# A change to a kernel

A Trainium2 kernel in raw Bass. Each change is traced through the code before it is run; then its result is given, and at the end why.

## The inputs

From the reference program:

~~~python
D_MODEL = 1024
BATCH = 1
SEQ = 512
DEPTH = 2
GRID_W = 64
CTX_LEN = 256
FOUR_GROUPS = 4
FOUR_GC = D_MODEL // 8
FOUR_WIDTH = FOUR_GROUPS * FOUR_GC
NA_HEADS = 8
NA_HEAD_DIM = D_MODEL // 16
NA_WIDTH = NA_HEADS * NA_HEAD_DIM
NA_WIN_ROWS = 8
NA_WIN_COLS = 16
POOL_SIZES = (2, 4, 8, 16)
POOL_GC = D_MODEL // len(POOL_SIZES)
MLP_HIDDEN = 4 * D_MODEL
N_MOD = 6
RMS_EPS = 1e-6
N_EVEN = (DEPTH + 1) // 2
N_ODD = DEPTH // 2
DEPTH_2 = 1
ATTN_HEAD_DIM = 64
ATTN_Q_HEADS = 16
ATTN_KV_HEADS = 2
ATTN_GROUP = ATTN_Q_HEADS // ATTN_KV_HEADS
ATTN_WIDTH = ATTN_Q_HEADS * ATTN_HEAD_DIM
ATTN_KV_WIDTH = ATTN_KV_HEADS * ATTN_HEAD_DIM
WINDOW = 128
ATTN_BLOCK = 128
HGRN_EXPAND = 128
HGRN_HEADS = D_MODEL // HGRN_EXPAND
HGRN_K = HGRN_EXPAND
HGRN_V = D_MODEL // HGRN_HEADS
HGRN_KEY_WIDTH = HGRN_HEADS * HGRN_K
HGRN_WIDTH = HGRN_HEADS * HGRN_V
CHUNK = 64
FFN_HIDDEN = -(-(8 * D_MODEL) // (3 * 256)) * 256
EPS = 1e-6
NEG_INF = -1e30
IN_WIDTH = sum(IN_SPLITS)
def setup_inputs(seed=0):
    out = dict(first_inputs(seed))
    for name, value in second_inputs(seed + 1).items():
        if name != "x":
            out[name + "_2"] = value
    return out
def setup_inputs(seed=0):
    import zlib
    import numpy as np
    out = dict(_drawn_inputs(seed))
    spreads = {}
    factors = {'norm1_g': 5.946,
     'q_norm_g': 8.0,
     'k_norm_g': 8.0,
     'rpb': 8.0,
     'norm_mix_g_2': 4.952,
     'b_in_2': 8.0,
     'attn_sinks_2': 58.927,
     'hgrn_lb_logits_2': 8.0,
     'hgrn_norm_g_2': 8.0,
     'norm_ffn_g_2': 3.247}
    for name, (base, spread) in spreads.items():
        noise = np.random.default_rng([zlib.crc32(name.encode()), seed]).standard_normal(out[name].shape)
        drawn = base * np.exp(spread * noise) if base else spread * noise
        out[name] = __import__('jax').numpy.asarray(drawn.astype(out[name].dtype))
    for name, factor in factors.items():
        out[name] = (out[name] * factor).astype(out[name].dtype)
    return out
~~~

## The kernel

This version passes the check below. Parts that the changes do not touch are left out, as marked.

~~~python
from contextlib import ExitStack
import numpy as np
import concourse.bass as bass
from concourse import mybir
F32 = mybir.dt.float32
F32R = mybir.dt.float32r
ALU = mybir.AluOpType
ACT = mybir.ActivationFunctionType
AX_X = mybir.AxisListType.X
P = 128
D = 1024
KC = D // P
S = 512
L = 256
BC = 256
EPS = 1e-6
NEG = -1e30
SQ0 = 2
KB = 1024
NH, DH = 8, 64
ROWS, COLS, WIN = 8, 64, 32
QT, QC = 4, 16
W0 = [0, 8, 24, 32]
TOFF = [16, 8, 8, 0]
TMASK = [0, 1, 1, 2]
FG = 4
RAW = 4
PLAN = [("v", 2), ("k", 2), ("q", 2), ("f", 2), ("wout", 4), ("mlp0", 32), ("pool", 4), ("mlp1", 32),
# ... lines 29 to 33 left out
BLOCKS = _at
NORM = {"x": 0, "ctx": 1, "mlp0": 2, "pool": 3, "mlp1": 4, "mix2": 5, "ffn": 6, "final": 7}
H_FROM = {"mlp0": FIRST["wout"], "pool": FIRST["mlp0"] + 28, "mix2": FIRST["mlp1"] + 28,
          "ffn": FIRST["wout2"], "final": FIRST["ffn"] + 30}
MOD0, MOD1 = 16, 24
C_ID, C_OND, C_ONH, C_ONE, C_EPS, C_EPSQ, C_ONV, C_END = 0, 128, 256, 384, 385, 386, 387, 515
V_G1, V_G2, V_QG, V_KG, V_MIX, V_FFN, V_FIN, V_PS, V_HG, V_BQ, V_BK, V_BGA, V_BGB, V_BHQ, V_BHF, V_BHG, V_LB, V_SINK, V_END = (
    0, 16, 32, 33, 34, 42, 50, 58, 66, 74, 82, 83, 91, 99, 107, 115, 123, 139, 155)
HG_HEADS = 8
def build_program(nc, t):
    es = ExitStack()
    with es:
        def sem(name):
            return es.enter_context(nc.semaphore(name))
        base = 16512
        def at(name, shape, dt, offset):
            return nc.alloc_sbuf_tensor_at(name, shape, dt, offset=base + offset)
# ... lines 51 to 57 left out
        con = at("con", [P, C_END + 5], F32, o); o += 2080
        vec = at("vec", [P, V_END + 5], F32, o); o += 640
        bmod = at("bmod", [P, 96], F32, o); o += 384
        modc = at("modc", [P, 96], F32, o); o += 384
        modx = at("modx", [P, 16], F32, o); o += 64
        gm = at("gm", [P, 6, KC], F32, o); o += 192
        lbs = at("lbs", [P, 3, KC], F32, o); o += 96
        csil = at("csil", [P, KC, 2], F32, o); o += 64
        craw = at("craw", [P, KC, 2], F32, o); o += 64
        stat = at("stat", [P, 20, 2], F32, o); o += 160
        rc = at("rc", [P, 2, 4], F32, o); o += 32
        A = (o + 31) // 32 * 32
        modf = at("modf", [P, 8, KC, BC], F32, A)
        ctxT = at("ctxT", [P, KC, L], F32, A + 64 * KB)
        modrow = at("modrow", [2, 2048], F32, A + 72 * KB)
        qT = at("qT", [P, 4, S], F32, A)
        kT = at("kT", [P, 4, S], F32, A + 8 * KB)
        kcT = at("kcT", [P, 4, L], F32, A + 16 * KB)
        vc = at("vc", [P, 2, S], F32, A + 20 * KB)
        fT = at("fT", [P, 4, S], F32, A + 24 * KB)
        vnat = at("vnat", [P, 4, S], F32, A + 24 * KB)
# ... lines 79 to 91 left out
        sq = at("sq", [P, 2, S], F32, A + 80 * KB)
        tt = at("tt", [P, 2, S], F32, A + 84 * KB)
# ... lines 94 to 139 left out
        bank = [nc.alloc_psum_tensor(f"bank{i}", [P, S], F32) for i in range(8)]
# ... lines 141 to 147 left out
        macc, mcol_full, mcol_used = sem("macc"), sem("mcol_full"), sem("mcol_used")
        csil_ready, modrow_full, modrow_copied, mod0_full, mod0_ready = (
            sem("csil_ready"), sem("modrow_full"), sem("modrow_copied"), sem("mod0_full"), sem("mod0_ready"))
        sq_ready, sq_added, sum_full, root_ready, rstd_ready, diag_ready, rms_full = (
            sem("sq_ready"), sem("sq_added"), sem("sum_full"), sem("root_ready"), sem("rstd_ready"), sem("diag_ready"), sem("rms_full"))
        t_ready, uhi_ready, ulo_ready = sem("t_ready"), sem("uhi_ready"), sem("ulo_ready")
        gain_ready = sem("gain_ready")
        ctx_full, ctx_free = sem("ctx_full"), sem("ctx_free")
        v_copied, vwin_in, tab_in, dft_in, w4_in = (
            sem("v_copied"), sem("vwin_in"), sem("tab_in"), sem("dft_in"), sem("w4_in"))
        hsq_ready, hsum_full, hroot_ready, hrstd_ready, hn_done = (
            sem("hsq_ready"), sem("hsum_full"), sem("hroot_ready"), sem("hrstd_ready"), sem("hn_done"))
        f_copied, cw_full, cw_ready, y_full, y_ready, four_full, four_hi, four_lo = (
            sem("f_copied"), sem("cw_full"), sem("cw_ready"), sem("y_full"), sem("y_ready"),
            sem("four_full"), sem("four_hi"), sem("four_lo"))
        tm_zero, tm_half, tm_ready, s_full, smax, nmax, p_exp, p_recip, p_norm = (
            sem("tm_zero"), sem("tm_half"), sem("tm_ready"), sem("s_full"), sem("smax"), sem("nmax"),
            sem("p_exp"), sem("p_recip"), sem("p_norm"))
        pt_full, pt_copied, o_full, o_hi, o_lo = sem("pt_full"), sem("pt_copied"), sem("o_full"), sem("o_hi"), sem("o_lo")
        square_ready, a_hi, a_lo = sem("square_ready"), sem("a_hi"), sem("a_lo")
        band_in, yp_full, yp_free = sem("band_in"), sem("yp_full"), sem("yp_free")
# ... lines 169 to 180 left out
            sem("osq_ready"), sem("osum_full"), sem("oroot_ready"), sem("orstd_ready"), sem("on_ready"), sem("on_gated"), sem("yh_ready"))
        y_hi, y_lo, m_hi, m_lo = sem("y_hi"), sem("y_lo"), sem("m_hi"), sem("m_lo")
        gs_ready, gz_ready, zv_ready, z_hi, z_lo, out_ready = (
            sem("gs_ready"), sem("gz_ready"), sem("zv_ready"), sem("z_hi"), sem("z_lo"), sem("out_ready"))
        out_done = sem("out_done")
        S2_BANKS = [(4, 5), (0, 1)]
        ITEMS2 = [(c, n) for c in range(KC) for n in range(4)]
        ident = con[:, C_ID:C_ID + P]
        ones_d = con[:, C_OND:C_OND + P]
        ones_h = con[:, C_ONH:C_ONH + P]
        ones_v = con[:, C_ONV:C_ONV + P]
        one_col = con[:, C_ONE:C_ONE + 1]
        eps_col = con[:, C_EPS:C_EPS + 1]
        epsq_col = con[:, C_EPSQ:C_EPSQ + 1]
        PROJ = 8
        def f32(x):
            return x.bitcast(F32)
        def mod(layer, j, k):
            return modc[:, 48 * layer + 8 * j + k:48 * layer + 8 * j + k + 1]
        def bank_of(b, half):
            return 2 * (b % 2) + half
        def used(b, q=0, per=0):
            return b // 2 + (per // 2) * q if per else b // 2
        def count(b, q=0, per=0):
            return b + per * q if per else b
        def chunks_of(b, per=0):
            return 2 if not per and FIRST["pool"] <= b < FIRST["pool"] + 4 else KC
        def wait_block(eng, b, q=0, per=0):
            eng.wait_ge(bank_full[bank_of(b, 1)], used(b, q, per) + 1)
        HN = [("k", 0), ("k", 1), ("kc", 0), ("k", 2), ("k", 3), ("q", 0), ("q", 1), ("q", 2), ("q", 3), ("kc", 1)]
        HN_AFTER = {(3, -1): 0, (3, 0): 1, (3, 1): 2, (4, 0): 3, (4, 1): 4, (5, 0): 5, (5, 1): 6, (6, 0): 7, (6, 1): 8, (7, 0): 9}
        def hn_place(i):
            kind, m = HN[i]
            if kind == "kc":
                return bank[4 + m][:, :], ctx_free, kcT[:, 2 * m:2 * m + 2, :].rearrange("p a n -> p (a n)")
            b = {"k": 2, "q": 4}[kind] + m // 2
            return bank[bank_of(b, m % 2)][:, :], bank_free[bank_of(b, m % 2)], (kT if kind == "k" else qT)[:, m, :]
        def hn_wait(eng, i):
            kind, m = HN[i]
            if kind == "kc":
                eng.wait_ge(ctx_full, 3 + m)
            else:
                b = {"k": 2, "q": 4}[kind] + m // 2
                eng.wait_ge(bank_full[bank_of(b, m % 2)], used(b) + 1)
        def hn_wait_done(eng, i):
            kind, m = HN[i]
            if kind == "kc":
                eng.wait_ge(ctx_free, 3 + m)
            else:
                b = {"k": 2, "q": 4}[kind] + m // 2
                eng.wait_ge(bank_free[bank_of(b, m % 2)], used(b) + 1)
        def norm_sqs(name):
            return sqs0 if name in ("x", "ctx") else sqs1
        def norm_banks(name):
            return (bank[2], bank[3]) if name == "x" else (bank[6], bank[7])
        def mod_summed(eng, m, q=0, per=0):
            eng.wait_ge(macc, 8 * (m + 1) + 8 * per * q if per else 8 * (m + 1))
        def h_wait(eng, name, k):
            if name in ("x", "ctx"):
                if k == 0:
                    eng.wait_ge(x_in if name == "x" else ctx_in, 16)
                return
            if name == "mlp1":
                eng.wait_ge(yp_free, k + 1)
                return
            b = H_FROM[name] + k // 2
            eng.wait_ge(bank_free[bank_of(b, k % 2)], used(b) + 1)
        def qf_block(n):
            return FIRST["hgrn"] + 2 * n
        def v_block(n):
            return FIRST["hgrn"] + 4 * (n // 2) + 1
        def g_block(n):
            return FIRST["hgrn"] + 4 * (n // 2) + 3
        def periods(heads_after):
            return range(HG_HEADS + heads_after)
        def is_head(n):
            return 0 <= n < HG_HEADS
        ITEMS = [(hp, q, e) for hp in range(4) for q in range(QT) for e in range(2)]
        def by_column(x, lo, n):
            return x.rearrange("p (r c) -> p r c", c=COLS)[:, :, lo:lo + n]
        block = es.enter_context(nc.Block())
        @block.sync
        def _(sp):
            def load(b, src, q=0, per=0, nk=KC):
                if per or b >= RAW:
                    sp.wait_ge(split_hi, count(b - RAW + 1, q, per))
                    sp.wait_ge(split_lo, count(b - RAW + 1, q, per))
                sp.dma_start(raw[:, b % RAW, 0:nk, :], src).then_inc(raw_full[b % RAW], 16)
            def load_mod(m, q=0, per=0):
                if m < 2 and not per:
                    sp.wait_ge(modrow_full, 8)
                else:
                    mod_summed(sp, m - 2, q, per)
                sp.dma_start(mraw[:, m % 2], t["w_modr"][count(m, q, per)]).then_inc(mraw_full[m % 2], 16)
            sp.dma_start(craw[:], t["c_cols"]).then_inc(c_in, 16)
            sp.dma_start(con[:, 0:C_END], t["consts"]).then_inc(const_in, 16)
            sp.dma_start(vec[:, 0:V_END], t["vecs"]).then_inc(const_in, 16)
            sp.dma_start(bmod[:], t["b_mod"]).then_inc(const_in, 16)
            sp.dma_start(modf[:, 0], t["w_modf"][0]).then_inc(modf_in[0], 16)
# ... lines 280 to 343 left out
            for dst, src in ((cm, "cm"), (cmask, "cmask"), (bhrow, "bhrow")):
                sp.dma_start(dst[:], t[src]).then_inc(hg_in, 16)
            b0 = FIRST["hgrn"]
            with sp.Fori(0, 4) as q:
# ... lines 348 to 365 left out
        def _(act):
            def split(b, q=0, per=0):
                s = b % RAW
                act.wait_ge(raw_full[s], 16 * (b // RAW + 1) + 16 * (per // RAW) * q if per else 16 * (b // RAW + 1))
                if per or b >= 2:
                    act.wait_ge(bank_full[bank_of(b, 1)], used(b, q, per))
                if 2 <= b < 4:
                    act.wait_ge(ctx_full, b - 1)
                nk = chunks_of(b, per)
                act.activation(wh[:, b % 2, 0:nk], raw[:, s, 0:nk], ACT.Copy).then_inc(split_hi, 1)
            def squares(name, src, ks, n=S):
                i = NORM[name]
                for k in ks:
                    h_wait(act, name, k)
                    if k >= 2:
                        act.wait_ge(sq_added, 6 * i + max(k - 2, 1))
                    elif i:
                        act.wait_ge(sum_full, i)
                    act.activation(sq[:, k % 2, 0:n], src[:, k, :], ACT.Square).then_inc(sq_ready, 1)
            def root(name, n=S):
                i = NORM[name]
                act.wait_ge(sum_full, i + 1)
                act.activation(rc[:, 0, 0:n // P], norm_banks(name)[0][:, 0:n // P], ACT.Sqrt, bias=eps_col).then_inc(root_ready, 1)
            def highs(name, shift, hi, n=S):
                i = NORM[name]
                for k in range(KC):
                    act.wait_ge(t_ready, 8 * i + k + 1)
                    if shift is None:
                        ins = act.activation(hi[:, k, :], tt[:, k % 2, 0:n], ACT.Copy)
                    else:
                        ins = act.activation(hi[:, k, :], tt[:, k % 2, 0:n], ACT.Identity, bias=shift(k))
                    ins.then_inc(uhi_ready, 1)
# ... lines 398 to 404 left out
            squares("ctx", ctxT, range(KC), L)
            split(1)
            root("ctx", L)
            highs("ctx", lambda k: modx[:, k:k + 1], uch, L)
            def hn_square(i):
                hn_wait(act, i)
                if i >= 2:
                    act.wait_ge(hsum_full, i - 1)
                act.activation(sq[:, i % 2], hn_place(i)[0], ACT.Square).then_inc(hsq_ready, 1)
            def hn_root(i):
                act.wait_ge(hsum_full, i + 1)
                if i >= 2:
                    hn_wait_done(act, i - 2)
                if HN[i][0] == "q":
                    act.activation(tt[:, i % 2], bank[6][:], ACT.Sqrt, bias=epsq_col, scale=float(DH)).then_inc(hroot_ready, 1)
                else:
                    act.activation(tt[:, i % 2], bank[6][:], ACT.Sqrt, bias=eps_col).then_inc(hroot_ready, 1)
            for b in range(8):
                if b:
                    split(b + 1)
                if b in (1, 2):
                    act.wait_ge(ctx_full, b)
                    act.activation(vc[:, :, BC * (b - 1):BC * b], bank[3 + b][:].rearrange("p (a n) -> p a n", a=2), ACT.Copy).then_inc(ctx_free, 1)
                if b == 2:
                    hn_square(0)
                    hn_square(1)
                for half in range(2):
                    for at_ in ((b, -1), (b - 1, 1)) if half == 0 else ((b, 0),):
                        if at_ in HN_AFTER:
                            i = HN_AFTER[at_]
                            hn_root(i)
                            if i + 2 < len(HN):
                                hn_square(i + 2)
                    bi = bank_of(b, half)
                    if b < 2:
                        act.wait_ge(bank_full[bi], used(b) + 1)
                        act.activation(vnat[:, 2 * half:2 * half + 2, BC * b:BC * b + BC],
                                       bank[bi][:].rearrange("p (a n) -> p a n", a=2), ACT.Copy).then_inc(bank_free[bi], 1)
                    if b >= 6:
                        act.wait_ge(bank_full[bi], used(b) + 1)
                        if b == 6 and half == 0:
                            act.wait_ge(vwin_in, 16 * 32)
                        act.activation(fT[:, 2 * (b - 6) + half, :], bank[bi][:], ACT.Copy).then_inc(bank_free[bi], 1)
            for g in range(FG):
                act.wait_ge(y_full, 2 * g + 1)
                if g:
                    act.wait_ge(four_full, g)
                act.activation(ysb[:, 0:2, :], bank[6][:].rearrange("p (a n) -> p a n", a=2), ACT.Copy).then_inc(y_ready, 1)
                act.wait_ge(y_full, 2 * g + 2)
                act.activation(ysb[:, 2:4, :], bank[7][:].rearrange("p (a n) -> p a n", a=2), ACT.Copy).then_inc(y_ready, 1)
                act.wait_ge(four_full, g + 1)
                act.activation(uh[:, g, :], bank[4 + g % 2][:], ACT.Copy).then_inc(four_hi, 1)
            def exp(i):
                act.wait_ge(nmax, i + 1)
                act.activation(sc[:, i % 2], sc[:, i % 2], ACT.Exp, bias=stat[:, 1, i % 2:i % 2 + 1],
                               accum_out=stat[:, 2, i % 2:i % 2 + 1]).then_inc(p_exp, 1)
            def copy_pt(i):
                act.wait_ge(pt_full, i + 1)
                if i >= 2:
                    act.wait_ge(o_full, i - 1)
                act.activation(pT[:, i % 2], bank[6 + i % 2][:], ACT.Copy).then_inc(pt_copied, 1)
            def o_high(hp):
                act.wait_ge(o_full, 8 * hp + 8)
                act.activation(uh[:, 4 + hp, :].rearrange("p (r w c) -> p w r c", r=ROWS, c=QC),
                               bank[2 + hp % 2][:].rearrange("p (w r c) -> p w r c", r=ROWS, c=QC), ACT.Copy).then_inc(o_hi, 1)
            for i in range(len(ITEMS) + 3):
                if i >= 3:
# ... lines 472 to 506 left out
            for g in range(FG):
                split(b0 + g + 1)
                for half in range(2):
                    bi = bank_of(b0 + g, half)
                    act.wait_ge(bank_full[bi], used(b0 + g) + 1)
                    act.activation(zt[:, g, 2 * half:2 * half + 2, :], bank[bi][:].rearrange("p (a n) -> p a n", a=2), ACT.Copy).then_inc(bank_free[bi], 1)
            squares("mlp1", h, range(KC))
            root("mlp1")
# ... lines 515 to 527 left out
            def exp2(i):
                act.wait_ge(sink_ready, i + 1)
                act.activation(stat[:, 6 + 10 * (i % 2), :], stat[:, 5 + 10 * (i % 2), :], ACT.Exp).then_inc(p2_exp, 1)
                for e in range(2):
                    x = sc2[:, i % 2, 256 * e:256 * e + 256]
                    act.activation(x, x, ACT.Exp, bias=stat[:, 4 + 10 * (i % 2), e:e + 1], accum_out=stat[:, 7 + 10 * (i % 2), e:e + 1]).then_inc(p2_exp, 1)
            def copy_pt2(i):
                act.wait_ge(pt2_full, i + 1)
                if i >= 2:
                    act.wait_ge(o2_full, i - 1)
                act.activation(pT2[:, i % 2], bank[6 + i % 2][:], ACT.Copy).then_inc(pt2_copied, 1)
            def o2_high(c):
                act.wait_ge(o2_full, 4 * c + 4)
                act.activation(ah[:, c, :], bank[2 + c % 2][:], ACT.Copy).then_inc(o2_hi, 1)
# ... lines 542 to 562 left out
            def head_exps(n):
                act.wait_ge(cum_full, n + 1)
                if n:
                    act.wait_ge(st_done, 7 * n)
                for e, (src, sgn) in enumerate(((5, 1.0), (5, -1.0), (6, 1.0), (7, 1.0))):
                    act.activation(ex[:, e], bank[src][:], ACT.Exp, scale=sgn).then_inc(ex_done, 1)
            def head_gate(n):
                b, half = g_block(n), n % 2
                act.wait_ge(bank_full[bank_of(b, half)], used(b) + 1)
                if n >= 2:
                    act.wait_ge(yh_ready, n - 1)
                act.activation(hg[:, n % 2], bank[bank_of(b, half)][:], ACT.Sigmoid, bias=vec[:, V_BHG + n:V_BHG + n + 1]).then_inc(bank_free[bank_of(b, half)], 1)
            def head_q(n):
                b = qf_block(n)
                act.wait_ge(bank_full[bank_of(b, 0)], used(b) + 1)
                if n:
                    act.wait_ge(bank_free[bank_of(b - 2, 0)], used(b - 2) + 1)
                act.activation(sgm[:], bank[bank_of(b, 0)][:], ACT.Sigmoid, bias=vec[:, V_BHQ + n:V_BHQ + n + 1]).then_inc(q_sig, 1)
            def head_turned(n):
                act.wait_ge(krt_full, n + 1)
                if n:
                    act.wait_ge(upd_full, n)
                act.activation(krt[:].rearrange("p a n -> p (a n)"), bank[4][:], ACT.Copy).then_inc(krt_copied, 1)
            def head_f(n):
                b = qf_block(n)
                bi = bank_of(b, 1)
                act.wait_ge(bank_full[bi], used(b) + 1)
                if n:
                    act.wait_ge(lft_full, n)
                act.activation(lf[:], bank[bi][:], ACT.Sigmoid, bias=vec[:, V_BHF + n:V_BHF + n + 1]).then_inc(f_sig, 1)
                if n >= 2:
                    act.wait_ge(kr_done, n - 1)
                act.activation(hk[:, n % 2], bank[bi][:], ACT.Sigmoid, bias=lbs[:, 2, n:n + 1], scale=-1.0).then_inc(bank_free[bi], 1)
            def head_lft(n):
                act.wait_ge(lft_full, n + 1)
                act.activation(lft[:].rearrange("p a n -> p (a n)"), bank[4][:], ACT.Copy).then_inc(lft_copied, 1)
            def head_log(n):
                act.wait_ge(f_lin, n + 1)
                act.activation(lf[:], lf[:], ACT.Ln).then_inc(f_log, 1)
            def head_norm(n):
                act.wait_ge(oh_full, n + 1)
                act.activation(osq[:], bank[5][:], ACT.Square).then_inc(osq_ready, 1)
                act.wait_ge(osum_full, n + 1)
                if n:
                    act.wait_ge(yh_ready, n)
                act.activation(ort[:], bank[4][:], ACT.Sqrt, bias=eps_col).then_inc(oroot_ready, 1)
# ... lines 609 to 648 left out
            def gate_units(j, n, q=0, per=0, n_per=0):
                for half in range(2):
                    b = b0 + j
                    bi = bank_of(b, half)
                    act.wait_ge(bank_full[bi], used(b, q, per) + 1)
                    act.wait_ge(gz_ready, SQ0 + (n + half - 1 + n_per * q if per else n + half - 1))
                    act.activation(gs[:, half], bank[bi][:], ACT.Sigmoid).then_inc(gs_ready, 1)
# ... lines 656 to 671 left out
            def split(b, q=0, per=0):
                pool.wait_ge(split_hi, count(b, q, per) + 1)
                nk = chunks_of(b, per)
                pool.tensor_tensor(wl[:, b % 2, 0:nk], raw[:, b % RAW, 0:nk], f32(wh[:, b % 2, 0:nk]), ALU.subtract).then_inc(split_lo, 1)
# ... lines 676 to 708 left out
            def mlp(layer, after):
                def group(q, last=False):
                    for j in range(8):
                        split(FIRST[f"mlp{layer}"] + j + 1, q, 8)
                        if last and j > 4:
                            add_squares(after, (2 * (j - 5), 2 * (j - 5) + 1))
                with pool.Fori(0, 3) as q:
                    group(q)
                group(3, True)
                add_squares(after, (6,))
# ... lines 719 to 744 left out
        def _(pe):
            def passes(out, ah_, al_, bh, bl, first, last):
                pe.matmul(out, ah_, bh, start=first, stop=False)
                pe.matmul(out, ah_, bl, start=False, stop=False)
                return pe.matmul(out, al_, bh, start=False, stop=last)
# ... lines 750 to 764 left out
            def normed(name):
                return lambda k: pe.wait_ge(ulo_ready, 8 * NORM[name] + k + 1)
            def product_by_token(b, first=0, nk=KC, ready=None):
                pe.wait_ge(split_lo, b + 1)
                for half in range(2):
                    bi = bank_of(b, half)
                    if b >= 2:
                        pe.wait_ge(bank_free[bi], used(b))
                    for a in range(2):
                        tok = slice(P * (2 * half + a), P * (2 * half + a) + P)
                        for k in range(nk):
                            if ready and half == 0 and a == 0:
                                ready(first + k)
                            last = passes(bank[bi][:, BC * a:BC * a + BC], uh[:, first + k, tok], ul[:, first + k, tok], wh[:, b % 2, k, :], wl[:, b % 2, k, :], k == 0, k == nk - 1)
                    last.then_inc(bank_full[bi], 1)
            def norm_sum(name, n=S):
                i, (sums_, rms) = NORM[name], norm_banks(name)
                pe.wait_ge(sq_added, 6 * i + 6)
                for a in range(n // P):
                    pe.matmul(sums_[:, a:a + 1], norm_sqs(name)[:, P * a:P * a + P], ones_d[:, 0:1], start=(a == 0), stop=False, skip_group_check=True)
                pe.wait_ge(sq_ready, 8 * i + 8)
                for a in range(n // P):
                    last = pe.matmul(sums_[:, a:a + 1], sq[:, 1, P * a:P * a + P], ones_d[:, 0:1], start=False, stop=(a == n // P - 1), skip_group_check=True)
                last.then_inc(sum_full, 1)
                pe.wait_ge(diag_ready, i + 1)
                pe.matmul(rms[:, 0:n], ones_d, diag[:, 0:n // P, :].rearrange("p a n -> p (a n)"), start=True, stop=True).then_inc(rms_full, 1)
            def mod_columns(m, q=0, per=0):
                if per or m:
                    pe.wait_ge(mcol_used, count(m, q, per))
                mod_summed(pe, m, q, per)
                for a in range(2):
                    last = pe.matmul(bank[7][:, a:a + 1], acc[:, m % 2, P * a:P * a + P], one_col, start=True, stop=True)
                last.then_inc(mcol_full, 1)
# ... lines 798 to 804 left out
                    last = pe.matmul(bank[4 + i // 2][0:2, BC * (i % 2):BC * (i % 2) + BC], csil[:, k, :], modf[:, i, k, :], start=(k == 0), stop=(k == KC - 1))
                last.then_inc(modrow_full, 1)
            for j in range(16):
                if j % 4 == 0:
                    pe.wait_ge(modrow_copied, j // 4 + 1)
                last = pe.matmul(bank[0][:, 2 * j:2 * j + 2], modrow[0:2, P * j:P * j + P], ident[0:2, 0:2], start=True, stop=True)
            last.then_inc(mod0_full, 1)
            def head_sum(i):
                pe.wait_ge(hsq_ready, i + 1)
                if i:
                    pe.wait_ge(hroot_ready, i)
                pe.matmul(bank[6][:], ones_h, sq[:, i % 2], start=True, stop=True).then_inc(hsum_full, 1)
            product_by_token(0, ready=normed("x"))
            norm_sum("ctx", L)
            product_by_token(1)
            pe.wait_ge(ulo_ready, 16)
            def beside(b):
                def after(half):
                    if (b, half) in HN_AFTER:
                        head_sum(HN_AFTER[b, half])
                    if half == 0:
                        mod_columns(b - 1)
                return after
            for b in range(2):
                for a in range(2):
                    tok = slice(P * a, P * a + P)
                    for k in range(KC):
                        last = passes(bank[4 + b][:, BC * a:BC * a + BC], uch[:, k, tok], ucl[:, k, tok], wh[:, b % 2, k, :], wl[:, b % 2, k, :], k == 0, k == KC - 1)
                last.then_inc(ctx_full, 1)
            mod_columns(0)
            for b in range(2, 8):
                pe.wait_ge(split_lo, b + 1)
                if b < 4:
                    pe.wait_ge(ctx_free, b - 1)
                    for half in range(2):
                        w = slice(P * half, P * half + P)
                        for k in range(KC):
                            last = passes(bank[2 + b][:, L * half:L * half + L], wh[:, b % 2, k, w], wl[:, b % 2, k, w], uch[:, k, :], ucl[:, k, :], k == 0, k == KC - 1)
                    last.then_inc(ctx_full, 1)
                    beside(b)(-1)
                product(b, uh, ul, after=beside(b))
            mod_columns(PROJ - 1)
            pe.wait_ge(w4_in, 32)
            pe.wait_ge(ctx_free, 4)
            for g in range(FG):
                for a in range(2):
                    last = pe.matmul(bank[4 + g // 2][:, 2 * P * (g % 2) + P * a:2 * P * (g % 2) + P * a + P], cs[:, P * a:P * a + P], w4[:, g, :], start=True, stop=True)
                if g % 2:
                    last.then_inc(cw_full, 1)
            def fourier_y(g):
                if g == 0:
                    pe.wait_ge(bank_free[bank_of(7, 0)], used(7) + 1)
                    pe.wait_ge(bank_free[bank_of(7, 1)], used(7) + 1)
                    pe.wait_ge(cw_ready, 2)
                    pe.wait_ge(hroot_ready, 10)
                    pe.wait_ge(mcol_used, PROJ)
                for i in range(4):
                    if i % 2 == 0 and g:
                        pe.wait_ge(y_ready, 2 * g - 1 + i // 2)
                    last = pe.matmul(bank[6 + i // 2][:, 2 * P * (i % 2):2 * P * (i % 2) + 2 * P], fT[:, g, P * i:P * i + P], cw[:, g, :], start=True, stop=True)
                    if i % 2:
                        last.then_inc(y_full, 1)
            def fourier_out(g):
                if g == 0:
                    pe.wait_ge(dft_in, 32)
# ... lines 870 to 875 left out
                last.then_inc(four_full, 1)
            for g in range(FG):
                fourier_y(g)
                fourier_out(g)
            def scores(i):
                hp, w, e = ITEMS[i]
                r = slice(64 * e, 64 * e + 64)
                if i < 2:
                    pe.wait_ge(four_lo, 3 + i)
                    for n in range(len(HN)):
                        hn_wait_done(pe, n)
                else:
                    pe.wait_ge(smax, i - 1)
                qv = qT[r, hp, P * w:P * w + P]
                pe.matmul(bank[4 + i % 2][:, 0:256], qv, by_column(kT[r, hp, :], W0[w], WIN), start=True, stop=True)
                pe.matmul(bank[4 + i % 2][:, 256:512], qv, kcT[r, hp, :], start=True, stop=True).then_inc(s_full, 1)
            def turn(i):
                pe.wait_ge(p_norm, i + 1)
                if i < 2:
                    pe.wait_ge(y_ready, 8)
                else:
                    pe.wait_ge(pt_copied, i - 1)
                for c in range(4):
                    last = pe.transpose(bank[6 + i % 2][:, P * c:P * c + P], pn[:, i % 2, P * c:P * c + P], ident)
                last.then_inc(pt_full, 1)
# ... lines 901 to 991 left out
            def turn2(i):
                pe.wait_ge(p2_norm, 2 * (i + 1))
                if i >= 2:
                    pe.wait_ge(pt2_copied, i - 1)
                for c in range(4):
                    last = pe.transpose(bank[6 + i % 2][:, P * c:P * c + P], pn2[:, i % 2, P * c:P * c + P], ident)
                last.then_inc(pt2_full, 1)
# ... lines 999 to 1021 left out
            def turn_log(n):
                pe.wait_ge(f_log, n + 1)
                if n:
                    pe.wait_ge(krt_copied, n)
                for a in range(4):
                    last = pe.transpose(bank[4][:, P * a:P * a + P], lf[:, P * a:P * a + P], ident)
                last.then_inc(lft_full, 1)
            def sums(n):
                pe.wait_ge(lft_copied, n + 1)
                if n:
                    pe.wait_ge(on_ready, n)
                    pe.wait_ge(osq_ready, n)
                for e in range(3):
                    for a in range(4):
                        last = pe.matmul(bank[5 + e][:, P * a:P * a + P], lft[:, a, :], cm[:, e, :], start=True, stop=True)
                last.then_inc(cum_full, 1)
# ... lines 1038 to 1051 left out
            def updates(n):
                pe.wait_ge(krt_copied, n + 1)
                for half in range(2):
                    pe.wait_ge(bank_free[bank_of(v_block(n), half)], used(v_block(n)) + 1)
                for j in range(8):
                    r = slice(64 * (j % 2), 64 * (j % 2) + 64)
                    last = pe.matmul(bank[6 + j % 2][:, P * (j // 2):P * (j // 2) + P], krt[r, j // 2, :],
                                     hv[r, n // 2 % 2, j // 2, P * (n % 2):P * (n % 2) + P], start=True, stop=True)
                last.then_inc(upd_full, 1)
# ... lines 1061 to 1071 left out
            def out_sum(n):
                pe.wait_ge(osq_ready, n + 1)
                if is_head(n + 1):
                    pe.wait_ge(lft_copied, n + 2)
                pe.matmul(bank[4][:], ones_v, osq[:], start=True, stop=True).then_inc(osum_full, 1)
# ... lines 1077 to 1135 left out
        def _(dve):
            def norm_factor(name, n=S):
                i, c = NORM[name], n // P
                dve.wait_ge(root_ready, i + 1)
                dve.reciprocal(rc[:, 1, 0:c], rc[:, 0, 0:c]).then_inc(rstd_ready, 1)
                dve.wait_ge(rstd_ready, i + 1)
                dve.scalar_tensor_tensor(diag[:, 0:c, :], ident.rearrange("p (a n) -> p a n", a=1).to_broadcast([P, c, P]), float(D),
                                         rc[:, 1, 0:c].rearrange("p (a n) -> p a n", n=1).to_broadcast([P, c, P]), ALU.mult, ALU.mult).then_inc(diag_ready, 1)
            def norm(name, src, gain, shift, hi, lo, n=S):
                i, rms = NORM[name], norm_banks(name)[1]
                dve.wait_ge(rms_full, i + 1)
                def scaled(k):
                    if k >= 2:
                        dve.wait_ge(ulo_ready, 8 * i + k - 1)
                    dve.scalar_tensor_tensor(tt[:, k % 2, 0:n], src[:, k, :], gain(k), rms[:, 0:n], ALU.mult, ALU.mult).then_inc(t_ready, 1)
                def low(k):
                    dve.wait_ge(uhi_ready, 8 * i + k + 1)
                    if shift is None:
                        ins = dve.tensor_tensor(lo[:, k, :], tt[:, k % 2, 0:n], f32(hi[:, k, :]), ALU.subtract)
                    else:
                        ins = dve.scalar_tensor_tensor(lo[:, k, :], tt[:, k % 2, 0:n], shift(k), f32(hi[:, k, :]), ALU.add, ALU.subtract)
                    ins.then_inc(ulo_ready, 1)
                for k in range(KC + 1):
                    if k < KC:
                        scaled(k)
                    if k:
                        low(k - 1)
            def gain_of(n, scale, g):
                dve.scalar_tensor_tensor(gm[:, n, :], scale, 1.0, g, ALU.add, ALU.mult).then_inc(gain_ready, 1)
                dve.wait_ge(gain_ready, n + 1)
            def mod_sum(m, q=0, per=0):
                n = 8 * m + 8 * per * q if per else 8 * m
                dve.wait_ge(mraw_full[m % 2], 16 * (m // 2 + 1) + 8 * per * q if per else 16 * (m // 2 + 1))
                if per or m >= 2:
                    dve.wait_ge(mcol_full, count(m - 1, q, per))
                dve.tensor_scalar(acc[:, m % 2], mraw[:, m % 2, 0], csil[:, 0, 0:1], None, ALU.mult).then_inc(macc, 1)
                for k in range(1, KC):
                    dve.wait_ge(macc, n + k)
                    dve.scalar_tensor_tensor(acc[:, m % 2], mraw[:, m % 2, k], csil[:, k, 0:1], acc[:, m % 2], ALU.mult, ALU.add).then_inc(macc, 1)
            def mod_store(m, q=0, per=0):
                dve.wait_ge(mcol_full, count(m + 1, q, per))
                c = 16 + 2 * m
                if per:
                    c = c + 2 * per * q
                    out, b = modc[:, bass.ds(c, 2)], bmod[:, bass.ds(c, 2)]
                else:
                    out, b = modc[:, c:c + 2], bmod[:, c:c + 2]
                dve.tensor_tensor(out, bank[7][:, 0:2], b, ALU.add).then_inc(mcol_used, 1)
# ... lines 1184 to 1189 left out
            both = bank[0][:, 0:32].rearrange("p (j a) -> p j a", a=2)
            dve.tensor_tensor(modc[:, 0:16], both[:, :, 0], bmod[:, 0:16], ALU.add).then_inc(mod0_ready, 1)
            dve.tensor_tensor(modx[:, :], both[:, :, 1], bmod[:, 0:16], ALU.add).then_inc(mod0_ready, 1)
            dve.wait_ge(mod0_ready, 2)
            gain_of(0, modc[:, 8:16], vec[:, V_G1:V_G1 + 8])
            gain_of(1, modx[:, 8:16], vec[:, V_G1:V_G1 + 8])
            norm("x", h, lambda k: gm[:, 0, k:k + 1], lambda k: mod(0, 0, k), uh, ul)
            norm_factor("ctx", L)
            norm("ctx", ctxT, lambda k: gm[:, 1, k:k + 1], lambda k: modx[:, k:k + 1], uch, ucl, L)
            def hn_scale(i):
                src, free, out = hn_place(i)
                dve.wait_ge(hroot_ready, i + 1)
                dve.reciprocal(tt[:, i % 2], tt[:, i % 2]).then_inc(hrstd_ready, 1)
                dve.wait_ge(hrstd_ready, i + 1)
                if HN[i][0] != "q":
                    dve.scalar_tensor_tensor(out, src, vec[:, V_KG:V_KG + 1], tt[:, i % 2], ALU.mult, ALU.mult).then_inc(free, 1)
                    return
                for w in range(QT):
                    last = dve.scalar_tensor_tensor(out[:, P * w:P * w + P].rearrange("p (r c) -> p r c", c=QC), by_column(src, QC * w, QC),
                                                    vec[:, V_QG:V_QG + 1], by_column(tt[:, i % 2], QC * w, QC), ALU.mult, ALU.mult)
                last.then_inc(free, 1)
            mod_sum(0)
            mod_sum(1)
            mod_store(0)
            mod_sum(2)
            for b in range(2, 8):
                for half in (-1, 0, 1):
                    if half == 0:
                        mod_store(b - 1)
                    if (b, half) in HN_AFTER:
                        hn_scale(HN_AFTER[b, half])
                    if half == 0 and b + 1 < PROJ:
                        mod_sum(b + 1)
            mod_store(PROJ - 1)
            for a in range(2):
                dve.wait_ge(cw_full, a + 1)
                dve.tensor_copy(cw[:, 2 * a:2 * a + 2, :].rearrange("p a n -> p (a n)"), bank[4 + a][:]).then_inc(cw_ready, 1)
            for g in range(FG):
                dve.wait_ge(four_hi, g + 1)
                dve.tensor_tensor(ul[:, g, :], bank[4 + g % 2][:], f32(uh[:, g, :]), ALU.subtract).then_inc(four_lo, 1)
# ... lines 1230 to 1239 left out
            def normalise(i):
                dve.wait_ge(p_exp, i + 1)
                dve.reciprocal(stat[:, 3, i % 2:i % 2 + 1], stat[:, 2, i % 2:i % 2 + 1]).then_inc(p_recip, 1)
                dve.wait_ge(p_recip, i + 1)
                if i >= 2:
                    dve.wait_ge(pt_full, i - 1)
                dve.tensor_scalar(pn[:, i % 2], sc[:, i % 2], stat[:, 3, i % 2:i % 2 + 1], None, ALU.mult).then_inc(p_norm, 1)
            def o_low(hp):
                dve.wait_ge(o_hi, hp + 1)
                for w in range(QT):
                    out = by_column(ul[:, 4 + hp, :], QC * w, QC)
                    src = bank[2 + hp % 2][:, P * w:P * w + P].rearrange("p (r c) -> p r c", c=QC)
                    last = dve.tensor_tensor(out, src, by_column(f32(uh[:, 4 + hp, :]), QC * w, QC), ALU.subtract)
                last.then_inc(o_lo, 1)
# ... lines 1254 to 1261 left out
            def add_to_h(b, m, gate, q=0, per=0):
                bi = bank_of(b, m % 2)
                dve.wait_ge(bank_full[bi], used(b, q, per) + 1)
                if gate is None:
                    ins = dve.tensor_tensor(h[:, m, :], bank[bi][:], h[:, m, :], ALU.add)
                else:
                    ins = dve.scalar_tensor_tensor(h[:, m, :], bank[bi][:], gate, h[:, m, :], ALU.mult, ALU.add)
                ins.then_inc(bank_free[bi], 1)
# ... lines 1270 to 1355 left out
            def o2_low(c):
                dve.wait_ge(o2_hi, c + 1)
                dve.tensor_tensor(al[:, c, :], bank[2 + c % 2][:], f32(ah[:, c, :]), ALU.subtract).then_inc(o2_lo, 1)
# ... lines 1359 to 1403 left out
            def head_q(n):
                b = qf_block(n)
                dve.wait_ge(q_sig, n + 1)
                if n >= 2:
                    dve.wait_ge(qb_done, n - 1)
                dve.scalar_tensor_tensor(hq[:, n % 2], bank[bank_of(b, 0)][:], vec[:, V_BHQ + n:V_BHQ + n + 1], sgm[:], ALU.add, ALU.mult).then_inc(bank_free[bank_of(b, 0)], 1)
            def head_mask(n):
                dve.wait_ge(att_full, n + 1)
                dve.copy_predicated(att[:], cmask[:], bank[5][:]).then_inc(att_done, 1)
            def head_f(n):
                b = qf_block(n)
                dve.wait_ge(f_sig, n + 1)
                dve.tensor_scalar(lf[:], lf[:], lbs[:, 1, n:n + 1], lbs[:, 0, n:n + 1], ALU.mult, ALU.add).then_inc(f_lin, 1)
                dve.wait_ge(bank_free[bank_of(b, 1)], used(b) + 1)
                dve.tensor_scalar(hk[:, n % 2], hk[:, n % 2], lbs[:, 1, n:n + 1], None, ALU.mult).then_inc(k_done, 1)
            def head_states(n):
                dve.wait_ge(upd_full, n + 1)
                dve.tensor_copy(st[:, 1, :], bank[6][:, 0:P]).then_inc(st_done, 1)
                for j in range(1, 7):
                    dve.wait_ge(st_done, 7 * n + j)
                    dve.scalar_tensor_tensor(st[:, j + 1, :], st[:, j, :], ex[:, 2, 64 * j + 63:64 * j + 64], bank[6 + j % 2][:, P * (j // 2):P * (j // 2) + P],
                                             ALU.mult, ALU.add).then_inc(st_done, 1)
            def pair_values(n, half):
                b, i = v_block(n), n // 2
                bi = bank_of(b, half)
                dve.wait_ge(bank_full[bi], used(b) + 1)
                if i >= 2:
                    dve.wait_ge(oh_full, n - 2)
                row = bhrow[:, n:n + 2, :].rearrange("p a n -> p (a n)").rearrange("p (a n) -> p a n", a=1)
                dve.tensor_tensor(hv[:, i % 2, 2 * half:2 * half + 2, :], bank[bi][:].rearrange("p (a n) -> p a n", a=2), row.to_broadcast([P, 2, BC]), ALU.add)\
                   .then_inc(bank_free[bi], 1)
            def head_copy(n):
                dve.wait_ge(osq_ready, n + 1)
                dve.tensor_scalar(onum[:], bank[5][:], vec[:, V_HG + n:V_HG + n + 1], None, ALU.mult).then_inc(on_ready, 1)
# ... lines 1438 to 1508 left out
def blocks(w, kc=KC):
    rows, cols = w.shape
    return np.ascontiguousarray(w.reshape(rows // P, P, cols // BC, BC).transpose(2, 1, 0, 3))
def by_feature(v):
    v = np.asarray(v).reshape(-1, P)
    return np.ascontiguousarray(v.T)
def layout(i):
# ... lines 1516 to 1534 left out
    t["vecs"] = np.concatenate([by_feature(x) for x in (
        i["norm1_g"], i["norm2_g"], np.tile(i["q_norm_g"][0], 2), np.tile(i["k_norm_g"][0], 2), i["norm_mix_g_2"], i["norm_ffn_g_2"],
# ... lines 1537 to 1556 left out
    con = np.zeros((P, C_END), f)
# ... lines 1558 to 1597 left out
    t["cmask"] = np.tile(upto, (1, 4)).astype(np.uint32)
    return {k: np.ascontiguousarray(v) for k, v in t.items()}
def kernel(**inputs):
# ... lines 1601 to 1604 left out
    t = {k: nc.dram_tensor(f"in_{k}", a.shape, mybir.dt.from_np(a.dtype), kind="ExternalInput").ap() for k, a in arrays.items()}
    t["out"] = nc.dram_tensor("out_0_dram", (P, KC, S), F32, kind="ExternalOutput").ap()
# ... lines 1607 to 1611 left out
~~~

## The check

Each version is built for the chip and then run in the instruction-level simulator with its race detector on. The run must end, and the outputs must be finite and agree with the reference within bounds. A version can fail by a data race, a semaphore race, a deadlock, NaN or inf, wrong values, a read of memory that it has not written, or a refusal by the build. The simulator fills memory that was never written with NaN and refuses most reads of bytes that still belong to an earlier tile.

## Change 1, to the kernel above

~~~diff
--- before.py
+++ after.py
@@ -66,6 +66,7 @@
         craw = at("craw", [P, KC, 2], F32, o); o += 64
         stat = at("stat", [P, 20, 2], F32, o); o += 160
         rc = at("rc", [P, 2, 4], F32, o); o += 32
+        hst = at("hst", [P, 2, 2, 8], F32, o); o += 128
         A = (o + 31) // 32 * 32
         modf = at("modf", [P, 8, KC, BC], F32, A)
         ctxT = at("ctxT", [P, KC, L], F32, A + 64 * KB)
@@ -155,8 +156,8 @@
         ctx_full, ctx_free = sem("ctx_full"), sem("ctx_free")
         v_copied, vwin_in, tab_in, dft_in, w4_in = (
             sem("v_copied"), sem("vwin_in"), sem("tab_in"), sem("dft_in"), sem("w4_in"))
-        hsq_ready, hsum_full, hroot_ready, hrstd_ready, hn_done = (
-            sem("hsq_ready"), sem("hsum_full"), sem("hroot_ready"), sem("hrstd_ready"), sem("hn_done"))
+        hsq_ready, hsum_full, hroot_ready, hrstd_ready, hbc_full, hn_done = (
+            sem("hsq_ready"), sem("hsum_full"), sem("hroot_ready"), sem("hrstd_ready"), sem("hbc_full"), sem("hn_done"))
         f_copied, cw_full, cw_ready, y_full, y_ready, four_full, four_hi, four_lo = (
             sem("f_copied"), sem("cw_full"), sem("cw_ready"), sem("y_full"), sem("y_ready"),
             sem("four_full"), sem("four_hi"), sem("four_lo"))
@@ -187,7 +188,7 @@
         ITEMS2 = [(c, n) for c in range(KC) for n in range(4)]
         ident = con[:, C_ID:C_ID + P]
         ones_d = con[:, C_OND:C_OND + P]
-        ones_h = con[:, C_ONH:C_ONH + P]
+        ones_h = con[:, C_ONH:C_ONH + P:DH]
         ones_v = con[:, C_ONV:C_ONV + P]
         one_col = con[:, C_ONE:C_ONE + 1]
         eps_col = con[:, C_EPS:C_EPS + 1]
@@ -222,7 +223,9 @@
             else:
                 b = {"k": 2, "q": 4}[kind] + m // 2
                 eng.wait_ge(bank_full[bank_of(b, m % 2)], used(b) + 1)
-        def hn_wait_done(eng, i):
+        def hn_sums(i):
+            return bank[7][:, 16 + 8 * (i % 2):24 + 8 * (i % 2)]
+        def hn_wait_copied(eng, i):
             kind, m = HN[i]
             if kind == "kc":
                 eng.wait_ge(ctx_free, 3 + m)
@@ -411,14 +414,20 @@
                 if i >= 2:
                     act.wait_ge(hsum_full, i - 1)
                 act.activation(sq[:, i % 2], hn_place(i)[0], ACT.Square).then_inc(hsq_ready, 1)
+            def hn_copy(i):
+                src, free, _ = hn_place(i)
+                if i >= 2:
+                    act.wait_ge(hn_done, i - 1)
+                gain = vec[:, V_QG:V_QG + 1] if HN[i][0] == "q" else vec[:, V_KG:V_KG + 1]
+                act.activation(tt[:, i % 2], src, ACT.Copy, scale=gain).then_inc(free, 1)
             def hn_root(i):
                 act.wait_ge(hsum_full, i + 1)
                 if i >= 2:
-                    hn_wait_done(act, i - 2)
+                    act.wait_ge(hrstd_ready, i - 1)
                 if HN[i][0] == "q":
-                    act.activation(tt[:, i % 2], bank[6][:], ACT.Sqrt, bias=epsq_col, scale=float(DH)).then_inc(hroot_ready, 1)
+                    act.activation(hst[:, 0, i % 2, :], hn_sums(i), ACT.Sqrt, bias=epsq_col, scale=float(DH)).then_inc(hroot_ready, 1)
                 else:
-                    act.activation(tt[:, i % 2], bank[6][:], ACT.Sqrt, bias=eps_col).then_inc(hroot_ready, 1)
+                    act.activation(hst[:, 0, i % 2, :], hn_sums(i), ACT.Sqrt, bias=eps_col).then_inc(hroot_ready, 1)
             for b in range(8):
                 if b:
                     split(b + 1)
@@ -427,12 +436,15 @@
                     act.activation(vc[:, :, BC * (b - 1):BC * b], bank[3 + b][:].rearrange("p (a n) -> p a n", a=2), ACT.Copy).then_inc(ctx_free, 1)
                 if b == 2:
                     hn_square(0)
+                    hn_copy(0)
                     hn_square(1)
                 for half in range(2):
                     for at_ in ((b, -1), (b - 1, 1)) if half == 0 else ((b, 0),):
                         if at_ in HN_AFTER:
                             i = HN_AFTER[at_]
                             hn_root(i)
+                            if i + 1 < len(HN):
+                                hn_copy(i + 1)
                             if i + 2 < len(HN):
                                 hn_square(i + 2)
                     bi = bank_of(b, half)
@@ -811,9 +823,19 @@
             last.then_inc(mod0_full, 1)
             def head_sum(i):
                 pe.wait_ge(hsq_ready, i + 1)
+                if i >= 2:
+                    pe.wait_ge(hroot_ready, i - 1)
+                for a in range(4):
+                    last = pe.matmul(hn_sums(i)[:, 2 * a:2 * a + 2], sq[:, i % 2, P * a:P * a + P], ones_h, start=True, stop=True)
+                last.then_inc(hsum_full, 1)
+            def head_spread(i):
+                pe.wait_ge(hrstd_ready, i + 1)
                 if i:
-                    pe.wait_ge(hroot_ready, i)
-                pe.matmul(bank[6][:], ones_h, sq[:, i % 2], start=True, stop=True).then_inc(hsum_full, 1)
+                    pe.wait_ge(hn_done, i)
+                for a in range(4):
+                    for e in range(2):
+                        last = pe.matmul(bank[6][DH * e:DH * e + DH, P * a:P * a + P], hst[:, 1, i % 2, 2 * a + e:2 * a + e + 1].to_broadcast([P, DH]), ident, start=True, stop=True)
+                last.then_inc(hbc_full, 1)
             product_by_token(0, ready=normed("x"))
             norm_sum("ctx", L)
             product_by_token(1)
@@ -821,7 +843,12 @@
             def beside(b):
                 def after(half):
                     if (b, half) in HN_AFTER:
-                        head_sum(HN_AFTER[b, half])
+                        i = HN_AFTER[b, half]
+                        if i:
+                            head_spread(i - 1)
+                        head_sum(i)
+                    if (b, half) == (7, 1):
+                        head_spread(len(HN) - 1)
                     if half == 0:
                         mod_columns(b - 1)
                 return after
@@ -857,6 +884,7 @@
                     pe.wait_ge(bank_free[bank_of(7, 1)], used(7) + 1)
                     pe.wait_ge(cw_ready, 2)
                     pe.wait_ge(hroot_ready, 10)
+                    pe.wait_ge(hn_done, 10)
                     pe.wait_ge(mcol_used, PROJ)
                 for i in range(4):
                     if i % 2 == 0 and g:
@@ -882,8 +910,7 @@
                 r = slice(64 * e, 64 * e + 64)
                 if i < 2:
                     pe.wait_ge(four_lo, 3 + i)
-                    for n in range(len(HN)):
-                        hn_wait_done(pe, n)
+                    pe.wait_ge(hn_done, len(HN))
                 else:
                     pe.wait_ge(smax, i - 1)
                 qv = qT[r, hp, P * w:P * w + P]
@@ -1196,18 +1223,19 @@
             norm("x", h, lambda k: gm[:, 0, k:k + 1], lambda k: mod(0, 0, k), uh, ul)
             norm_factor("ctx", L)
             norm("ctx", ctxT, lambda k: gm[:, 1, k:k + 1], lambda k: modx[:, k:k + 1], uch, ucl, L)
+            def hn_invert(i):
+                dve.wait_ge(hroot_ready, i + 1)
+                if i >= 2:
+                    dve.wait_ge(hbc_full, i - 1)
+                dve.reciprocal(hst[:, 1, i % 2, :], hst[:, 0, i % 2, :]).then_inc(hrstd_ready, 1)
             def hn_scale(i):
-                src, free, out = hn_place(i)
-                dve.wait_ge(hroot_ready, i + 1)
-                dve.reciprocal(tt[:, i % 2], tt[:, i % 2]).then_inc(hrstd_ready, 1)
-                dve.wait_ge(hrstd_ready, i + 1)
-                if HN[i][0] != "q":
-                    dve.scalar_tensor_tensor(out, src, vec[:, V_KG:V_KG + 1], tt[:, i % 2], ALU.mult, ALU.mult).then_inc(free, 1)
-                    return
-                for w in range(QT):
-                    last = dve.scalar_tensor_tensor(out[:, P * w:P * w + P].rearrange("p (r c) -> p r c", c=QC), by_column(src, QC * w, QC),
-                                                    vec[:, V_QG:V_QG + 1], by_column(tt[:, i % 2], QC * w, QC), ALU.mult, ALU.mult)
-                last.then_inc(free, 1)
+                hn_wait_copied(dve, i)
+                dve.wait_ge(hbc_full, i + 1)
+                out, x, r = hn_place(i)[2], tt[:, i % 2], bank[6][:]
+                if HN[i][0] == "q":
+                    out = out.rearrange("p (w r c) -> p w r c", r=ROWS, c=QC)
+                    x, r = (y.rearrange("p (r w c) -> p w r c", w=QT, c=QC) for y in (x, r))
+                dve.tensor_tensor(out, x, r, ALU.mult).then_inc(hn_done, 1)
             mod_sum(0)
             mod_sum(1)
             mod_store(0)
@@ -1217,7 +1245,12 @@
                     if half == 0:
                         mod_store(b - 1)
                     if (b, half) in HN_AFTER:
-                        hn_scale(HN_AFTER[b, half])
+                        i = HN_AFTER[b, half]
+                        if i:
+                            hn_scale(i - 1)
+                        hn_invert(i)
+                    if (b, half) == (7, 1):
+                        hn_scale(len(HN) - 1)
                     if half == 0 and b + 1 < PROJ:
                         mod_sum(b + 1)
             mod_store(PROJ - 1)
~~~

### Trace

1. Hunks, in order.
- `hst` [P,2,2,8] F32 is added below `A`, 128 bytes per partition.
- Semaphore `hbc_full` is added; `hn_done` already existed.
- `ones_h` shrinks to two columns, at step DH.
- `hn_sums(i)` is bank 7, columns 16:24 or 24:32. `hn_wait_done` becomes `hn_wait_copied`.
- ACT gains `hn_copy` (source to `tt`, increments the bank's free semaphore). `hn_root` now reads `hn_sums(i)` and writes `hst[:,0]`.
- PE: `head_sum` writes bank 7 with four 2-column matmuls. `head_spread` writes bank 6. `beside` places both; a last spread stands at (7,1).
- `fourier_y` and `scores` wait on `hn_done`.
- DVE: `hn_invert` writes `hst[:,1]`; `hn_scale` multiplies `tt` by bank 6. The schedule shifts one slot, with a last scale at (7,1).

2. Arithmetic. `head_sum` gives out[token, e] = sum over p of sq[p, token]·ones_h[p, e], in column 2a+e. The columns are C_ONH and C_ONH+64, one for each 64-row head if the constant is block diagonal as its earlier use implies; its fill is left out. `head_spread` uses a stationary [P,64] whose columns are all `hst[:,1,i%2,2a+e]`, and a moving `ident`: out[m,n] = hst[n]. It lands on partitions 64e to 64e+63, columns 128a+n. That is the right per-token factor. The gain is applied once, in `hn_copy`. The q scale DH and `epsq_col` are kept. The output view `(w r c)` matches the source view `(r w c)` permuted. The values are right.

3. Operands. The output partitions start at 0 or 64, which suits column tiling. PE and DVE may write and read these memories, and `hn_scale` has only one PSUM tensor input. The scale of `ACT.Copy` is a [P,1] pointer; the Trainium skill's ScalarE page allows pointer scales, and says nothing against Copy in particular. A zero-step stationary operand is not ruled on. Neither gives a failure.

4. Can the `tt` slots be overwritten early? `hn_copy(i)` waits `hn_done >= i-1`, hence scale(i-2). For i=0, `hn_square(0)` waited for block 2's `bank_full`, and PE issued block 2 after `pe.wait_ge(ulo_ready, 16)`, so the ctx norm has finished with `tt`. Closed. For `hst[:,0]`, root(i) waits `hrstd_ready >= i-1`. For `hst[:,1]`, invert(i) waits `hbc_full >= i-1`. For bank 6, spread(i) waits `hn_done >= i`. For the bytes of `hn_sums`, sum(i) waits `hroot_ready >= i-1`. All close.

5. Is there a cycle?
- Slot 0, (3,-1): PE sum(0); ACT root(0), copy(1), square(2); DVE invert(0).
- Slot 1, (3,0): PE spread(0) needs `hrstd_ready` 1, then sum(1), then `mod_columns(2)`. DVE `mod_store(2)`, scale(0), invert(1). ACT root(1), then copy(2), which waits `hn_done` 1, given by scale(0).
- Slot 5, (5,0): PE spread(4) needs invert(4) from slot 4 and `hn_done` 4, scale(3), also from slot 4. Then come sum(5) and `mod_columns(4)`; DVE's `mod_store(4)` can proceed.
- Slot 9, (7,0): spread(8) needs invert(8) and scale(7), both at (6,1). Then sum(9), `mod_columns(6)`, root(9), invert(9). At (7,1) spread(9) and scale(9) follow.
No wait points forward. The bank frees now come earlier, from ACT, after the square and copy in order. `ctx_free` runs 1, 2 (vc), 3 (item 2), 4 (item 9), all on ACT. No deadlock appears.

6. Bank 7 is now shared. Previously the head sums lived in bank 6, while `mod_columns` wrote `bank[7][:, a:a + 1]` and `mod_store` read `bank[7][:, 0:2]`. The new root reads bank 7 on ACT. Does anything order it against the modulation accesses?
Slot 1: PE issues `head_sum(1)`, which increments `hsum_full` to 2, and next `mod_columns(2)`. Its waits are `mcol_used >= 2` and `macc >= 24`. Neither speaks of ACT. ACT's root(1) waits only `hsum_full >= 2` and then reads `bank[7][:, 24:32]`. PE's write of `bank[7][:, 0:2]` and this read have no order, and both become ready just after the same matmul.
The accumulation bits do no harm: every matmul there is start and stop in one. But the bytes being disjoint does not settle it. The Trainium skill's PSUM page states that two engines on the same bank and quadrant at once collide, disjoint columns included, and that guards must go by bank and quadrant. Both accesses cover all 128 partitions.

7. The other side: DVE's `mod_store(2)` waits `mcol_full >= 3` and reads bank 7. ACT's root(1) is again unordered with it: DVE's first wait on ACT's `hroot_ready >= 2` stands in `hn_invert(1)`, after `mod_store(2)`. The same page counts read against read. The pattern repeats at (4,0), (5,0), (6,0) and (7,0), for roots 3, 5, 7 and 9.

8. PE's sums against DVE's stores: at (3,1), `head_spread(1)` waits `hrstd_ready >= 2`, and invert(1) follows `mod_store(2)` on DVE's in-order queue, so sum(2) is ordered. At (3,-1), sum(0) waits only `hsq_ready >= 1`; `mod_store(1)` at b=2 may still be pending. `mod_columns(1)` did not wait for its own store, and the printed waits before sum(0) do not include `mcol_used >= 2` (`product` is left out). That is another possible overlap in bank 7. The reverse, sum(i) against root(i-1), closes through spread(i-1) and `hrstd_ready >= i`.

9. Does the rest of the code treat a bank as the unit? `head_copy` makes DVE wait `osq_ready` before reading bank 5, which ACT also only reads. No bytes need that order, so the kernel guards even read against read by bank. The new bank-7 sharing drops that discipline.

10. The tail: `fourier_y(0)` waits `hroot_ready` 10, `hn_done` 10 and `mcol_used` PROJ before touching banks 6 and 7. `scores` waits `hn_done` 10 before reading `qT`, `kT` and `kcT`. Both close.

11. Weighing: values, slots and progress hold. The remaining fault is the unordered use of bank 7 by PE's `mod_columns` and DVE's `mod_store` beside ACT's `hn_root`, met first around slots 0 and 1. The missing order is certain. What stays uncertain is whether accesses to disjoint columns of one bank are reported. The forecast is a data race in the form of a PSUM bank conflict.

Verdict before the run: it fails with a data race (chance of passing: 38 in 100).

### Result

The version failed with a data race.

~~~text
PsumBankConflict: PSUM bank conflict (core 0): PE WRITE(bank7) and the earlier DVE READ(bank7) both use PSUM bank 7, partitions 0-31, and nothing orders them: the earlier instruction is DVE instruction #70 and engine PE is only synchronized with DVE instructions through #61.
Prior Instruction I-10791 : DVE TensorTensor wait:S[mcol_full]>=2 out=[dt.float32@modc_58_set+18:[[96, 128], [1, 2]]] in=[dt.float32@bank7_set:[[512, 128], [1, 2]], dt.float32@bmod_57_set+18:[[96, 128], [1, 2]]] op=AluOpType.add  update:S[mcol_used]++1
Current Instruction I-3687 :  PE Matmult wait:S[hsq_ready]>=1 out=[dt.float32@bank7_set+16:[[512, 128], [1, 2]]] in=[dt.float32@con_55_set+256:[[520, 128], [64, 2]], dt.float32@sq_89_set:[[1024, 128], [1, 128]]] start_tensor_calc=True stop_tensor_calc=True tile_size=(128, 128) tile_position=(0, 0) 
~~~

## Trying a fix

Step 8 found it: the PE write at `bank7`+16 is `head_sum(0)`, waiting `hsq_ready` 1; the DVE read is `mod_store(1)`, instruction #70, beyond PE's #61. PE needs `mcol_used` 2. Steps 6 and 7 need `hroot_ready` before each `mod_columns` that follows `head_sum`.

~~~diff
--- before.py
+++ after.py
@@ -826,4 +826,6 @@
                 if i >= 2:
                     pe.wait_ge(hroot_ready, i - 1)
+                elif i == 0:
+                    pe.wait_ge(mcol_used, 2)
                 for a in range(4):
                     last = pe.matmul(hn_sums(i)[:, 2 * a:2 * a + 2], sq[:, i % 2, P * a:P * a + P], ones_h, start=True, stop=True)
@@ -848,4 +850,6 @@
                             head_spread(i - 1)
                         head_sum(i)
+                        if half == 0:
+                            pe.wait_ge(hroot_ready, i + 1)
                     if (b, half) == (7, 1):
                         head_spread(len(HN) - 1)
~~~

`head_sum(0)` now follows `mod_store(1)`. For items 1, 3, 5, 7 and 9, `mod_columns` follows the root, and `mod_store` inherits that order through `mcol_full`. Later sums follow the stores through `hrstd_ready`. No new wait points forward: each odd root needs only sums and inverts issued earlier, and ACT reads no second half before it. Left-out aliases of `tt` or `hst`, and the untested broadcast stationary operand, remain the risk. Chance of passing: 77 in 100.

The patched version failed with a data race.

~~~text
RaceCondition: Single-core race (core 0)
WRITE(cw_92) without proper synchronization with prior op READ(tt_90) which is DVE instruction #135, but this WRITE is only synchronized with DVE instructions through #134.
Prior Instruction I-10950 : DVE TensorTensor wait:S[hbc_full]>=10 out=[dt.float32@kcT_72_set+512:[[1024, 128], [1, 512]]] in=[dt.float32@tt_90_set+512:[[1024, 128], [1, 512]], dt.float32@bank6_set:[[512, 128], [1, 512]]] op=AluOpType.mult  update:S[hn_done]++1
Current Instruction I-10956 : DVE TensorCopy wait:S[cw_full]>=2 out=[dt.float32@cw_92_set+512:[[1024, 128], [1, 512]]] in=[dt.float32@bank5_set:[[512, 128], [1, 512]]]  update:S[cw_ready]++1
~~~

### A second try, on top of the first

The bank 7 conflict is gone; a second fault that it hid now shows. The prior instruction, DVE #135, is `hn_scale(9)`, which reads `tt` slot 1 and raises `hn_done` to 10. The current one is the second `cw` copy, ordered only through #134. So `cw`, placed in left-out lines, overlaps `tt`. Formerly `hn_scale(9)` raised `ctx_free` to 4, and PE's wait on 4 before the `w4` products carried that order through `cw_full`. The change gave this increment to ACT's `hn_copy(9)`, so `cw_full` now vouches only for the source bank. DVE order alone does not count. The `cw` copies need `hn_done` 10; waiting on DVE, beside the writer, leaves PE's products free. PE's `fourier_y` and `scores` already wait for it.

~~~diff
--- before.py
+++ after.py
@@ -1259,4 +1259,5 @@
                         mod_sum(b + 1)
             mod_store(PROJ - 1)
+            dve.wait_ge(hn_done, len(HN))
             for a in range(2):
                 dve.wait_ge(cw_full, a + 1)
~~~

Ten scales raise `hn_done` to 10, all issued earlier on DVE, so the wait ends and both `cw` copies follow the last `tt` read. No increment moves and no space is added. The remaining risk is another left-out writer that took `ctx_free` or `bank_free` as proof of a finished scale; the printed ones are covered by `fourier_y` and `scores`, which makes a pass likely. Chance of passing: 84 in 100.

The patched version passed the check.

The run confirms that both patches together pass; the patched version was not run on a chip. They cure both faults and keep the change. They give up the overlap of odd roots with `mod_columns`; no run tested that hunk alone. Waiting inside the loop at `a` = 1 should also do, since the first `cw` copy was not reported; that was not run. "vouches only for the source bank" is false: `head_spread(9)` also carries `hn_done` 9. "needs only sums and inverts" is false: ACT's earlier `hn_copy(3)` waits for `hn_scale(1)`.

## Why change 1 failed

The rule that decides the first report, from the message and the Trainium skill's PSUM page, is ordering per bank and quadrant, disjoint columns included. The original was safe because its head sums used bank 6, leaving bank 7 to the modulation columns in this phase. A chip is exposed too: if the two overlap, the page gives `PSUM_COLLISION` and wrong reads. Whether they overlap in time was not run.

The second report rests on another rule, from its message: a write over bytes that the same engine read earlier needs a wait that carries the end of that read, directly or through another engine, or an explicit drain of that engine between the two. An increment moved to another engine no longer gives its waiters the order that they had from the old place, unless another wait restores it. No run shows whether a chip would meet this second fault.

The trace in hindsight. Step 8 decided the first report. It noted that `product` is left out; the message settles that nothing there orders the pair.

Step 11 is false in "The remaining fault is the unordered use of bank 7 by PE's `mod_columns` and DVE's `mod_store` beside ACT's `hn_root`". The first report involves no ACT access, and a second fault lay behind it. Its "values, slots and progress hold" is false too: the second `cw` copy wrote over a `tt` slot with no wait that carried the end of its last read. Its doubt about disjoint columns is settled: they are reported.

Step 4's "All close" is false for `tt`: it looked only at `hn_copy` as a later writer. Step 5 counted `ctx_free` as "all on ACT" without asking what its fourth increment had vouched for; the overlap itself stands in left-out lines.

Step 9's "No bytes need that order" is false. The `osq_ready` wait of `head_copy` is the only one printed there, and through ACT's `oh_full` wait it also orders DVE's read after PE's write of bank 5, so it does not show a guard of read against read.

No run reported the pairs of steps 6 and 7. The patched version orders them.

To carry over. When a change moves small results into spare columns of a PSUM bank already in use, list every engine's accesses to that bank and require an order, directly or through other engines, between any two accesses of different engines that share a quadrant, starting with the first new write against the last old read. When it moves a semaphore's increment to another engine, recheck everything that the old increment vouched for.
